# A change to a kernel

A Trainium2 kernel in Tile. Each change is traced through the code before it is run; then its result is given, and at the end why.

## The inputs

From the reference program:

~~~python
D_MODEL = 1024
BATCH = 1
SEQ = 512
DEPTH = 1
CHUNK = 64
Q_BLOCK = 128
SB_HEADS = 8
SB_HEAD_DIM = 64
SB_WIDTH = SB_HEADS * SB_HEAD_DIM
SSM_WIDTH = D_MODEL // 2
SSM_GROUP = 16
SSM_GROUPS = SSM_WIDTH // SSM_GROUP
SSM_STATE = 64
DT_MIN = 1e-3
DT_MAX = 1e-1
FFN_HIDDEN = ((8 * D_MODEL // 3 + 255) // 256) * 256
IN_SPLITS = (SB_WIDTH, 2 * SB_WIDTH, 3 * SB_WIDTH, 3 * SB_WIDTH + SSM_WIDTH,
             3 * SB_WIDTH + SSM_WIDTH + D_MODEL)
IN_COLS = 3 * SB_WIDTH + SSM_WIDTH + 2 * D_MODEL
N_MOD = 6
DEEPNORM_ALPHA = (2 * DEPTH) ** 0.25
DEEPNORM_BETA = (8 * DEPTH) ** -0.25
LN_EPS = 1e-5
kernel_name = "hybrid_sb_s5_deepnorm_adaln"
_first_inputs = setup_inputs
_narrow_inputs = setup_inputs
~~~

The reference program's inputs, by name, type and shape:

~~~text
x: float32 [1, 512, 1024]
c: float32 [1, 1024]
w_ada: float32 [1, 1024, 6144]
b_ada: float32 [1, 6144]
w_in: float32 [1, 1024, 4096]
w_sb_up: float32 [1, 512, 1024]
ssm_a_re: float32 [1, 32, 64]
ssm_a_im: float32 [1, 32, 64]
ssm_log_dt: float32 [1, 32]
ssm_b_re: float32 [1, 32, 64, 16]
ssm_b_im: float32 [1, 32, 64, 16]
ssm_c_re: float32 [1, 32, 16, 64]
ssm_c_im: float32 [1, 32, 16, 64]
ssm_d: float32 [1, 512]
w_glu: float32 [1, 512, 512]
b_glu: float32 [1, 512]
w_ssm_up: float32 [1, 512, 1024]
w_out: float32 [1, 1024, 1024]
ln1_g: float32 [1, 1024]
ln1_b: float32 [1, 1024]
w_ffn_in: float32 [1, 1024, 5632]
w_ffn_out: float32 [1, 2816, 1024]
ln2_g: float32 [1, 1024]
ln2_b: float32 [1, 1024]
~~~

## The kernel

This version passes the check below. Parts that the changes do not touch are left out, as marked.

~~~python
import math
from collections import deque
from contextlib import ExitStack, contextmanager
import numpy as np
import concourse.bacc as bacc
import concourse.bass as bass
import concourse.tile as tile
from concourse import mybir
from concourse.bass_utils import run_bass_kernel_spmd
from concourse.masks import make_identity
F32 = mybir.dt.float32
F32R = mybir.dt.float32r
I32 = mybir.dt.int32
AF = mybir.ActivationFunctionType
ALU = mybir.AluOpType
P = 128
S = 512
D = 1024
KC = D // P
NT = S // P
T = 4
NQ = 16
FH = 2816
NF = FH // P
ALPHA = 2.0 ** 0.25
EPS = 1e-5
BIG = 1e30
MAGIC = 1.5 * 2.0 ** 23
def _parts(x, bits):
    out = []
    for b in bits:
        m = 2.0 ** (b - 1 - math.floor(math.log2(abs(x))))
        out.append(math.floor(x * m) / m)
        x -= out[-1]
    return out + [float(np.float32(x))]
C1, C2, C3 = _parts(2 * math.pi, (8, 10))
C23 = float(np.float32(2 * math.pi - C1))
LN2A, LN2B = _parts(math.log(2.0), (14,))
NS = 53
NRAW = 8
NHI = 4
LATER = {**{("gate", i): 1 for i in range(9, 16)}, **{("up", i): 1 for i in range(4)}, ("out", 0): 1}
GPRE = 8
KEEP = 4
CUT = 3
PL = 5
TAIL = 256
ENG = "VGVVVGVGGGGVVGGG"
XE, BE, ME, HE = "VVVV", "VVVV", "VVAVAAAV", "VVVVVVVV"
LAST = 6
FIRST = 2
ND = (NF - FIRST) // 2
class Slots:
    def __init__(self, things):
        self.free = deque(things)
    def get(self):
        return self.free.popleft()
    def put(self, *things):
        self.free.extend(things)
def _build(tc, I, out):
    nc = tc.nc
    V, G = nc.vector, nc.gpsimd
    tt, ts, stt = V.tensor_tensor, V.tensor_scalar, V.scalar_tensor_tensor
    act, acopy = nc.scalar.activation, nc.scalar.copy
    cnt = [0]
    def nm(s):
        cnt[0] += 1
        return f"{s}_{cnt[0]}"
    names = ["first", "feed", "ssm", "qkv", "later", "attn", "gates", "mix", "ffn"]
    streams = {n: 100000 * (i + 1) for i, n in enumerate(names)}
    @contextmanager
    def prio(name):
        old = tc.cur_priority
        tc.cur_priority = streams[name]
        yield
        streams[name] = tc.cur_priority
        tc.cur_priority = old
    sig, lns = [], []
    @contextmanager
    def after(instrs):
        with ExitStack() as st:
            for i in instrs:
                st.enter_context(tc.issue_after(i.ins))
            yield
    def exp_table(instrs):
        with after(instrs):
            return nc.scalar.preload_act_table_set("natural_log_exp_and_others")
    const = tc.alloc_tile_pool(name="const", bufs=1)
    wp = tc.alloc_tile_pool(name="wp", bufs=2)
    psp = tc.alloc_tile_pool(name="psp", bufs=1, space=bass.MemoryType.PSUM)
    def ct(shape, s, dt=F32):
        return const.tile(shape, dt, tag=s, name=s)
    hbuf = [ct([P, KC, S], f"h{i}", F32R) for i in range(2)]
    hpairs = [[h[:, k, :] for h in hbuf] for k in range(KC)]
    places = deque(range(NS))
    tiles = {}
    def get(dt=F32):
        i = places.popleft()
        ap = const.tile([P, 512], dt, tag=f"s{i}", name=nm(f"s{i}"))
        tiles[id(ap)] = (i, ap)
        return ap
    def put(*aps):
        for ap in aps:
            places.append(tiles.pop(id(ap))[0])
    banks = [psp.tile([P, 512], F32, tag=f"b{i}", name=f"b{i}") for i in range(8)]
    def load(o, i):
        return tc.keep_in_program_order(nc.sync.dma_start(out=o, in_=i))
    def mm(o, lhsT, rhs, start, stop, **kw):
        return nc.tensor.matmul(o, lhsT, rhs, start=start, stop=stop, skip_group_check=True, **kw)
    def mm3(o, a, b, start, stop):
        r = mm(o, a[0], b[0], start, False)
        mm(o, a[0], b[1], False, False)
        mm(o, a[1], b[0], False, stop)
        return r
    def sub(dst, a, b, eng=V):
        return eng.tensor_tensor(dst, a, b, ALU.subtract)
    def lower(l, x, h, eng):
        if eng is None:
            act(l, x, AF.Copy, scale=-1.0)
            G.dma_start(out=l, in_=x, accum_op=ALU.add)
        else:
            sub(l, x, h, eng)
    def split(x, n=512, eng=V, keep=False):
        h, l = get(F32R), get(F32R)
        acopy(h[:, :n], x[:, :n])
        lower(l[:, :n], x[:, :n], h[:, :n], eng)
        if not keep:
            put(x)
        return h, l
    def unit(view, a, b, eng=V):
        with prio("feed"):
            raw = wp.tile([P, D], F32, tag="raw", name=nm("raw"), bufs=NRAW)
            load(raw.rearrange("p (a b) -> p a b", a=a), view)
            hi = wp.tile([P, D], F32R, tag="whi", name=nm("whi"), bufs=NHI)
            lo = wp.tile([P, D], F32R, tag="wlo", name=nm("wlo"), bufs=NHI)
            acopy(hi, raw)
            lower(lo, raw, hi, eng)
        return hi.rearrange("p (a b) -> p a b", a=a), lo.rearrange("p (a b) -> p a b", a=a)
    def slot_unit(view, a, b, eng=V):
        raw = wp.tile([P, D], F32, tag="raw", name=nm("raw"), bufs=NRAW)
        load(raw.rearrange("p (a b) -> p a b", a=a), view)
        return [split(raw[:, h * 512:(h + 1) * 512], 512, eng, keep=True) for h in range(2)]
    def bc(ap, shape, axes):
        for a in axes:
            ap = ap.unsqueeze(a)
        return ap.to_broadcast(shape)
    rows128 = lambda ap: ap.rearrange("(k p) n -> p k n", p=P)
    w_in, w_glu, w_up, w_sb = rows128(I["w_in"]), rows128(I["w_glu"]), rows128(I["w_ssm_up"]), rows128(I["w_sb_up"])
    w_o, w_f, w_d, w_ada = rows128(I["w_out"]), rows128(I["w_ffn_in"]), rows128(I["w_ffn_out"]), rows128(I["w_ada"])
    cv = ct([P, KC], "cv")
    bfm = ct([P, 48], "bfm")
    xs = [[get(), get()] for _ in range(NT)]
    spar_, sbc_ = get(), [get(), get()]
    spar = spar_[:, 0:64]
    with prio("first"):
        for i in range(NT):
            for j in range(2):
                load(xs[i][j], I["x"][i * P:(i + 1) * P, j * 512:(j + 1) * 512])
            if i == 1:
                load(cv, I["c_t"])
                load(bfm, I["b_ada_t"])
                load(spar, I["ssm_s"])
    nc.scalar.preload_act_table_set("natural_log_exp_and_others")
    ident = ct([P, P], "ident")
    make_identity(nc, ident)
    ones = ct([P, P], "ones")
    G.memset(ones, 1.0)
    cst = ct([P, 5], "cst")
    V.memset(cst[:, 0:1], 1.0)
    V.memset(cst[:, 1:2], EPS)
    V.memset(cst[:, 2:3], math.pi / 2)
    V.memset(cst[:, 3:4], -math.pi / 2)
    V.memset(cst[:, 4:5], 0.0)
    one_c, eps_c, hpi_c, nhpi_c, zero_c = (cst[:, i:i + 1] for i in range(5))
    ca = ct([P, KC], "ca")
    caz = ct([P, KC, 32], "caz")
    V.memset(caz, 0.0)
    act(ca, cv, AF.Exp, scale=-1.0)
    V.tensor_scalar_add(ca, ca, 1.0)
    V.reciprocal(ca, ca)
    V.tensor_mul(ca, ca, cv)
    V.tensor_copy(caz[:, :, 0:1], ca.unsqueeze(2))
    for j in (1, 4):
        V.tensor_scalar_add(bfm[:, j * 8:j * 8 + 8], bfm[:, j * 8:j * 8 + 8], 1.0)
    bview = bfm.rearrange("p (j k) -> p j k", j=6)
    def ada_acc(dst, src, n, init=None):
        m = D // n
        for k in range(KC):
            if k % m == 0:
                raw = wp.tile([P, D], F32, tag="raw", name=nm("ra"), bufs=NRAW).rearrange("p (k n) -> p k n", k=m)
                load(raw, src[:, k:k + m, :])
            r_ = raw[:, k % m, :]
            if k == 0 and init is None:
                ts(dst, r_, ca[:, 0:1], None, ALU.mult)
            else:
                stt(dst, r_, ca[:, k:k + 1], init if k == 0 else dst, ALU.mult, ALU.add)
    def ada_gate(j, i, dst):
        col = j * D + i * 256
        G.memset(dst, 0.0)
        load(dst[0:1, :], I["b_ada"][0:1, col:col + 256])
        ada_acc(dst, w_ada[:, :, col:col + 256], 256, dst)
    def ada_gate_pe(j, i, dst):
        col = j * D + i * 256
        G.memset(dst, 0.0)
        load(dst[0:1, :], I["b_ada"][0:1, col:col + 256])
        o = bk.get()
        for k0 in (0, 4):
            raw = wp.tile([P, D], F32, tag="raw", name=nm("ra"), bufs=NRAW).rearrange("p (k n) -> p k n", k=4)
            load(raw, w_ada[:, k0:k0 + 4, col:col + 256])
            for g in range(4):
                mm(o[32 * g:32 * g + 32, 0:256], caz[:, k0 + g, :], raw[:, g, :], k0 == 0, k0 == 4, tile_position=(0, 32 * g))
        tt(dst, o[:, 0:256], dst, ALU.add)
        bk.put(o)
    def bcast(name):
        g = []
        for i in range(2):
            x_ = get()
            load(x_, I[name][0:1, i * 512:(i + 1) * 512].partition_broadcast(P))
            g.append(x_)
        return g
    def norm_stats(halves, pre=()):
        st = wp.tile([P, 4, 6], F32, tag="st", name=nm("st"), bufs=4)
        mv = wp.tile([P, 4], F32, tag="mv", name=nm("mv"), bufs=8)
        for i, x in enumerate(halves):
            V.bn_stats(st[:, i, :], x)
        V.bn_aggr(mv[:, 0:2], st[:, 0:len(halves)].rearrange("p a b -> p (a b)"))
        with after(pre):
            act(mv[:, 2:3], mv[:, 1:2], AF.Ln, bias=eps_c)
            lns.append(act(mv[:, 2:3], mv[:, 2:3], AF.Exp, scale=-0.5))
        stt(mv[:, 3:4], mv[:, 0:1], -1.0, mv[:, 2:3], ALU.mult, ALU.mult)
        return mv[:, 0:1], mv[:, 2:3], mv[:, 3:4]
    def cols(slot, widths):
        o, r = 0, []
        for w in widths:
            r.append(slot[:, o:o + w])
            o += w
        assert o <= 512
        return r
    with prio("first"):
        stats = [norm_stats(x) for x in xs]
        for j in range(2):
            for i in range(NT):
                mu, rstd, nmr = stats[i]
                if j:
                    act(xs[i][j], xs[i][j], AF.Identity, bias=nmr, scale=rstd)
                else:
                    ts(xs[i][j], xs[i][j], mu, rstd, ALU.subtract, ALU.mult)
        pu, pq = banks[0:4], banks[4:6]
        hT = hpairs
    mods = {}
    ws_ = {}
    def prep(kc):
        with prio("first"):
            if kc < 2 or kc % 2 == 0:
                n = 1 if kc < 2 else 2
                raws = {}
                kk = KC // n
                for m in range(2):
                    for k in range(0, KC, kk):
                        raw = wp.tile([P, D], F32, tag=("whi", "wlo")[m], name=nm("wa"), bufs=NHI)
                        raws[k, m] = raw.rearrange("p (k n) -> p k n", n=n * P)
                for k in range(0, KC, step := kk // 2 if n == 1 else kk):
                    for m in range(2):
                        k1 = k - k % kk
                        load(raws[k1, m][:, k - k1:k - k1 + step], w_ada[:, k:k + step, m * D + kc * P:m * D + (kc + n) * P])
                pa = banks[6]
                nk = KC * n // 2
                for k in range(nk):
                    for g in range(4):
                        k_ = k if n == 2 else (g % 2) * nk + k
                        r = k_ % kk
                        mm(pa[32 * g:32 * g + 32, 0:P], caz[:, k_, :], raws[k_ - r, g // 2][:, r, g % n * P:g % n * P + P],
                           k == 0, k == nk - 1, tile_position=(0, 32 * g))
                ac = get()
# ... lines 275 to 294 left out
            for i in range(NT):
                nc.tensor.transpose(tp[:, i * P:(i + 1) * P], xs[i][kc // 4][:, (kc % 4) * P:(kc % 4 + 1) * P], ident)
            h = hT[kc]
            hf = get()
# ... lines 299 to 304 left out
            if kc % 4 == 3:
                put(*[x[kc // 4] for x in xs])
            ws_[kc] = wu_, wq_
    def ramp(kc):
        if kc + 1 < KC:
            prep(kc + 1)
        with prio("first"):
            (wu_, wq_), h = ws_.pop(kc), hT[kc]
            f, l = kc == 0, kc == KC - 1
            for m in range(T):
                tok = [a.rearrange("p (j l) -> p l j", l=T)[:, m, :] for a in h]
                mm3(pu[m], tok, wu_, f, l)
            for m in range(2):
                mm3(pq[m], [a[:, m * P:(m + 1) * P] for a in wq_], h, f, l)
            put(*wu_, *wq_)
# ... lines 320 to 322 left out
    def rounded(e, n, x, by, less=0.0):
        e.tensor_scalar(n, x, by, less, ALU.mult, ALU.subtract)
        e.tensor_scalar(n, n, MAGIC, MAGIC, ALU.add, ALU.subtract)
    def reduce_angle(e, p_, n, parts, less=0.125):
        rounded(e, n, p_, 1.0 / (2 * math.pi), less)
        for c in parts:
            e.scalar_tensor_tensor(p_, n, -c, p_, ALU.mult, ALU.add)
# ... lines 330 to 343 left out
    def sincos(sn, cs, a):
        for o, b in ((sn, nhpi_c), (cs, zero_c)):
            act(o, a, AF.Abs, bias=b)
            sins.append(act(o, o, AF.Sin, scale=-1.0, bias=hpi_c))
# ... lines 348 to 428 left out
    def fbank():
        fcnt[0] += 1
        return banks[6 + fcnt[0] % 2]
    def fm_one(view, h, K=KC, o=None, eng=V):
        w = unit(view, K, P, eng) if K == KC else view
        o = fbank() if o is None else o
        for kc in range(K):
            mm3(o, [x[:, kc, :] for x in w], h[kc], kc == 0, kc == K - 1)
        return o
    qT, kT, vT = ([get() for _ in range(4)] for _ in range(3))
    gm_acc, sf_acc = [], []
    gpre = [get() for _ in range(GPRE)]
    gs, gb = [], []
    def evac_q(p_, i, dst, scale):
        with prio("feed"):
            act(dst[i], p_, AF.Copy, scale=scale)
    U = [get() for _ in range(4)]
    with prio("first"):
        for l in range(T):
            for s in range(4):
                src = pu[l][:, s * P:(s + 1) * P].rearrange("p (q c) -> p q c", q=4)
                dst = U[s].rearrange("p (q l c) -> p q l c", q=4, l=T)[:, :, l, :]
                acopy(dst, src) if s % 2 else V.tensor_copy(dst, src)
    for m in range(2):
        evac_q(pq[m], m, qT, 0.125)
    bk = Slots(banks[0:6])
    sA, sB = slice(0, 64), slice(64, 128)
    def cmul_part(dst, x, y, z, w, op, nl, eng=V):
        a_, b_ = get(), get()
        a, b = (x_[:, :64 * nl].rearrange("p (q l c) -> p q l c", q=4, l=nl) for x_ in (a_, b_))
        eng.tensor_tensor(a, x, y, ALU.mult)
        eng.tensor_tensor(b, z, w, ALU.mult)
        eng.tensor_tensor(dst[sA][..., 0, :], a[sA], b[sA], op)
        eng.tensor_tensor(dst[sB][..., 1, :], a[sB], b[sB], op)
        put(a_, b_)
    def ssm_slice(s):
        q4 = slice(4 * s, 4 * s + 4)
        sn, cs = tabs[s]
        shb = [P, 4, T, 16]
        bl_ = [get(), get()]
        bl = [x.rearrange("p (q l g c) -> p q l g c", q=4, l=T, g=2) for x in bl_]
        for x in bl_:
            G.memset(x, 0.0)
        wr_, wi_ = bc(wbr[:, q4], shb, [3]), bc(wbi[:, q4], shb, [3])
        br_, bi_ = bc(b_re[:, q4], shb, [2]), bc(b_im[:, q4], shb, [2])
        cmul_part(bl[0], wr_, br_, wi_, bi_, ALU.subtract, T)
        cmul_part(bl[1], wr_, bi_, wi_, br_, ALU.add, T)
        LT = []
        for i in range(2):
            pt = bk.get()
            for q in range(4):
                nc.tensor.transpose(pt[:, q * P:(q + 1) * P], bl[i][:, q].rearrange("p l g c -> p (l g c)"), ident)
            LT.append(get())
            acopy(LT[i], pt)
            bk.put(pt)
        pt = bk.get()
        for q in range(4):
            nc.tensor.transpose(pt[:, q * P:(q + 1) * P], U[s][:, q * P:(q + 1) * P], ident)
        UT = get()
        acopy(UT, pt)
        bk.put(pt)
        put(U[s])
        shc = [P, 4, 5, 16]
        ce = []
        for i in range(2):
            x_ = wp.tile([P, D], F32, tag="raw", name=nm("ce"), bufs=NRAW)[:, 0:640]
            G.memset(x_, 0.0)
            ce.append(x_.rearrange("p (q l g c) -> p q l g c", q=4, l=5, g=2))
        l5 = [bc(x[:, q4, 0:5], shc, [3]) for x in (lre, lim, nre, nim)]
        cr_, ci_ = bc(c_re[:, q4], shc, [2]), bc(c_im[:, q4], shc, [2])
        cmul_part(ce[0], l5[0], cr_, l5[1], ci_, ALU.subtract, 5, G)
        cmul_part(ce[1], l5[3], cr_, l5[2], ci_, ALU.add, 5, G)
        pd = bk.get()
        bb = [get(), get()]
        for i in range(2):
            acopy(bb[i].rearrange("p (q l c) -> p q l c", q=4, l=T),
                  bc(bl[i][:, :, T - 1].rearrange("p q g c -> p q (g c)"), [P, 4, T, 32], [2]))
        put(*bl_)
        for q in range(4):
            for i in range(2):
                mm(pd[:, q * P:(q + 1) * P], bb[i][:, q * P:(q + 1) * P],
                   ce[i][:, q, 0:T].rearrange("p l g c -> p (l g c)"), i == 0 and q == 0, i == 1)
        put(*bb)
        Dm = get()
        G.memset(Dm, 0.0)
        D3 = as4(Dm)
        for l in range(T):
            rows = slice(32 * l, 32 * l + 32)
            acopy(D3[rows, :, 32 * l:P], as4(pd)[rows, :, 0:P - 32 * l])
        bk.put(pd)
        for q in range(4):
            stt(D3[:, q, :], ident, dsk[:, 4 * s + q:4 * s + q + 1], D3[:, q, :], ALU.mult, ALU.add)
        Sre, Sim = bk.get(), bk.get()
        for q in range(4):
            qs = slice(q * P, (q + 1) * P)
            mm(Sre[:, qs], LT[0][:, qs], UT[:, qs], q == 0, True)
            mm(Sim[:, qs], LT[1][:, qs], UT[:, qs], q == 0, True)
        put(*LT)
        rt = get()
        acopy(as4(rt), bc(mg[:, q4, 4], [P, 4, P], [2]))
        V.memset(as4(rt)[:, :, 0:1], 0.0)
        b1, b2, b3, b4 = (get() for _ in range(4))
        g1, g2, g3, g4 = b1, b2, b3, b4
        tt(g1, Sre, cs, ALU.mult)
        tt(g2, Sim, sn, ALU.mult)
        tt(g1, g1, g2, ALU.add)
        tt(g3, Sim, cs, ALU.mult)
        tt(g4, Sre, sn, ALU.mult)
        tt(g3, g3, g4, ALU.subtract)
        bk.put(Sre, Sim)
        V.tensor_tensor_scan(g2, rt, g1, 0.0, ALU.mult, ALU.add)
        V.tensor_tensor_scan(g4, rt, g3, 0.0, ALU.mult, ALU.add)
        xr, xi = get(), get()
        V.memset(as4(xr)[:, :, 0:1], 0.0)
        V.memset(as4(xi)[:, :, 0:1], 0.0)
# ... lines 544 to 550 left out
        py = bk.get()
        for q in range(4):
            qs = slice(q * P, (q + 1) * P)
            mm(py[:, qs], xr[:, qs], ce[0][:, q, 1:5].rearrange("p l g c -> p (l g c)"), q == 0, False)
            mm(py[:, qs], xi[:, qs], ce[1][:, q, 1:5].rearrange("p l g c -> p (l g c)"), False, False)
            mm(py[:, qs], UT[:, qs], Dm[:, qs], False, True)
        put(xr, xi, UT, Dm)
        y_ = get()
        acopy(y_.rearrange("p (l q c) -> p l q c", l=T, q=4), py.rearrange("p (q l c) -> p l q c", q=4, l=T))
        bk.put(py)
        return y_
    def qk_tile(i):
        o = fm_one(w_in[:, :, 256 + P * i:256 + P + P * i], hT, eng=None)
        if i < 2:
            evac_q(o, 2 + i, qT, 0.125)
        else:
            evac_q(o, i - 2, kT, 1.0)
    def v_tiles(i):
        us = [unit(w_in[:, k:k + 4, 1024 + 256 * i:1280 + 256 * i], 4, 256, None) for k in (0, 4)]
        for m2 in range(2):
            o = fbank()
            for m in range(2):
                tk = slice((2 * m2 + m) * P, (2 * m2 + m + 1) * P)
                for kc in range(KC):
                    mm3(o[:, m * 256:(m + 1) * 256], [a[:, tk] for a in hT[kc]],
                        [x[:, kc % 4, :] for x in us[kc // 4]], kc == 0 and m == 0, kc == KC - 1)
            with prio("feed"):
                for h in range(2):
                    acopy(vT[2 * i + h].rearrange("p (k c) -> p k c", k=NT)[:, 2 * m2:2 * m2 + 2, :],
                          o.rearrange("p (m c) -> p m c", m=2)[:, :, h * P:(h + 1) * P])
    def gate_w(i):
        col = (3072, 2048)[i // 8] + P * (i % 8)
        return w_in[:, :, col:col + P]
    glu_w = [w_glu[:, :, 128 * m:128 * m + 256] for m in (0, 2)]
    up_w = [[w[:, :, 256 * i:256 * i + 256] for w in (w_up, w_sb)] for i in range(4)]
    def gate_tile(i, eng):
        lst = (gs, gb)[i // 8]
        o = fm_one(gate_w(i), hT, eng=eng)
        with prio("feed"):
            g = gpre.pop(0) if gpre else get()
            acopy(g, o)
        lst.append(g)
    with prio("ssm"):
        ys = []
    dense = [lambda i=i: qk_tile(i) for i in range(6)] + [lambda i=i: v_tiles(i) for i in range(2)]
    for s in range(4):
        with prio("ssm"):
            ys.append(ssm_slice(s))
        with prio("qkv"):
            for f in dense[2 * s:2 * s + 2]:
                f()
    put(spar_, *sbc_, *spp)
    HALVES = [(0, [(384, [(0, 0, 256), (1, 256, 128)])]),
              (256, [(512, [(0, 0, 256), (1, 256, 256)]), (384, [(2, 0, 256), (3, 256, 128)])])]
    HEAD = slice(0, 64), slice(64, 128)
    attnT = []
    last_exp = []
    def half_head(a, q_, k_, kl, vs, at, q0, layout, Z):
        rows = HEAD[a]
        q2_, k2_ = q_[a], k_[a]
        first = lambda kb: max(q0, kb * P)
        loc = {kb: (i, o, w) for i, (n, bl) in enumerate(layout) for kb, o, w in bl}
        kbs = sorted(loc)
        for kb in kbs:
            i, o, w = loc[kb]
            ks, qs = slice(kb * P, kb * P + P), slice(first(kb), q0 + 256)
            oz = Z[i][:, o:o + w]
            mm(oz, k2_[:, ks], q2_[:, qs], o == 0, False)
            mm(oz, kl[a][:, ks], q2_[:, qs], False, False)
        twice = lambda x: x.unsqueeze(1).to_broadcast([P, 2, x.shape[-1]])
        blocks = [z.rearrange("p (b c) -> p b c", c=256) for z in Z]
        mm(blocks[-1][:, :, 0:P], bigI, twice(negtri), False, False)
        L = []
        for i, (n, bl) in enumerate(layout):
            e = get()
            ef = e[:, :n]
            ts(ef, Z[i][:, :n], 40.0, None, ALU.min)
            act(ef, ef, AF.Exp)
            act(ef, ef, AF.Ln, bias=one_c)
            tt(ef, Z[i][:, :n], ef, ALU.max)
            L.append(split(e, n))
        for i, (n, bl) in enumerate(layout):
            for l in L[i]:
                mm(Z[i][:, :n], negtri, l[:, :n], False, False)
        for p_ in range(2):
            last = L[-1][p_]
            if len(Z) > 1:
                mm(Z[0][:, 0:256], negones, L[0][p_][:, 256:512], False, False)
                mm(blocks[0], negones, twice(last[:, 0:256]), False, False)
                mm(blocks[0][:, :, P:256], negones, twice(last[:, 256:384]), False, p_ == 1)
            mm(Z[-1][:, P:256], negones, last[:, 256:384], False, p_ == 1)
        for l in L:
            put(*l)
        W = []
        for i, (n, bl) in enumerate(layout):
            e = get()
            last_exp.append(act(e[:, :n], Z[i][:, :n], AF.Exp))
            W.append(split(e, n, G))
        pa = Z[0][:, 0:256]
        for kb in kbs:
            i, o, w = loc[kb]
            vt = vs[a][:, kb * P:(kb + 1) * P]
# ... lines 653 to 660 left out
    def later(at):
        with prio("later"):
            for _ in range(LATER.get(at, 0)):
                i = len(pieces)
                pieces.append(at)
                if i % 2 == 0:
                    (gm_acc if i < 4 else sf_acc).append(get())
                if i < 4:
                    ada_gate(2, i, gm_acc[i // 2][:, i % 2 * 256:i % 2 * 256 + 256])
                    continue
                j = i - 4
                ada_acc(sf_acc[j // 2][:, j % 2 * 256:j % 2 * 256 + 256], w_ada[:, :, 3 * D + j * 256:3 * D + j * 256 + 256], 256)
# ... lines 673 to 708 left out
    with prio("mix"):
        for y_ in ys:
# ... lines 711 to 713 left out
            for l in range(T):
                nc.tensor.transpose(pt[:, l * P:(l + 1) * P], y_[:, l * P:(l + 1) * P], ident)
            x_ = get()
            acopy(x_.rearrange("p (j l) -> p l j", l=T), pt.rearrange("p (l j) -> p l j", l=T))
            bk.put(pt)
            put(y_)
            yT.append(x_)
    def sigmoid(o, i, **kw):
        with after(gelus + crit):
            sig.append(act(o, i, AF.Sigmoid, **kw))
# ... lines 724 to 801 left out
        def ln1_block(i):
            tk = slice(i * P, (i + 1) * P)
            z = []
            for h in range(2):
                p_ = po[i][h]
                z_ = get()
                tt(z_, p_, gmx[h], ALU.mult)
                bk.put(p_)
                if h:
                    (V, G)[XE[i] == "G"].tensor_tensor(z_, xr[i][h], z_, ALU.add)
                else:
                    stt(z_, xr[i][h], ALPHA, z_, ALU.mult, ALU.add)
                put(xr[i][h])
                z.append(z_)
            mu, rstd, nmr = norm_stats(z, [pre])
            act(z[1], z[1], AF.Identity, bias=nmr, scale=rstd)
            tt(z[1], z[1], l1g[1], ALU.mult)
            (V, G)[BE[i] == "G"].tensor_tensor(z[1], z[1], l1b[1], ALU.add)
            stt(z[0], z[0], mu, l1g[0], ALU.subtract, ALU.mult)
            stt(z[0], z[0], rstd, l1b[0], ALU.mult, ALU.add)
            x1.append(z)
            mu, rstd, nmr = norm_stats(z, [pre])
            for h in range(2):
                n1 = get()
                if h:
                    act(n1, z[h], AF.Identity, bias=nmr, scale=rstd)
                else:
                    ts(n1, z[h], rstd, nmr, ALU.mult, ALU.add)
                tp = bk.get()
                for k in range(4):
                    nc.tensor.transpose(tp[:, k * P:(k + 1) * P], n1[:, k * P:(k + 1) * P], ident)
                for k in range(4):
                    kc = 4 * h + k
                    ks = slice(k * P, (k + 1) * P)
                    if ME[2 * i + h] == "V":
                        ts(n1[:, ks], tp[:, ks], sfx[:, 1, kc:kc + 1], sfx[:, 0, kc:kc + 1], ALU.mult, ALU.add)
                    else:
                        act(n1[:, ks], tp[:, ks], AF.Identity, bias=sfx[:, 0, kc:kc + 1], scale=sfx[:, 1, kc:kc + 1])
                bk.put(tp)
                src = n1.rearrange("p (k n) -> p k n", k=4)
                hi, lo = (x[:, 4 * h:4 * h + 4, tk] for x in hbuf)
                acopy(hi, src)
                sub(lo, src, hi, (V, G)[HE[2 * i + h] == "G"])
                hf[h, i] = n1
        proj([0, 1])
        ps = bk.get()
        for j in range(16):
            mm(ps[:, j:j + 1], sf_acc[j // 4][:, j % 4 * P:j % 4 * P + P], ones[:, 0:1], j == 0, True)
        sfx = ct([P, 2, KC], "sfx")
        tt(sfx, ps[:, 0:16].rearrange("p (j k) -> p j k", j=2), bview[:, 3:5, :], ALU.add)
        bk.put(ps)
        put(*sf_acc)
        proj([2, 3])
        for x in mg2:
            put(*x)
        for k in range(KEEP):
            for x in wo[k]:
                put(*x)
        for i in range(NT):
            with prio("first"):
                ln1_block(i)
        put(*l1g, *l1b, *gmx)
    with prio("ffn"):
        first, wx = [], []
        for i in range(FIRST):
            for c in (0, FH):
                view = w_f[:, :, c + P * i:c + P * i + P]
                if len(first) < 2:
                    w = unit(view, KC, P, None)
                    w = [[x[:, k, :] for x in w] for k in range(KC)]
                else:
                    pair = slot_unit(view, KC, P, None)
                    wx += pair
                    w = [[x[:, k % 4 * P:k % 4 * P + P] for x in pair[k // 4]] for k in range(KC)]
                first.append(w)
        part = [get() for _ in range(FIRST)]
        def first_half(n0):
            ts_ = slice(n0, n0 + 256)
            for i in range(FIRST):
                o = bk.get()
                for c in range(2):
                    for kc in range(KC):
                        mm3(o[:, 256 * c:256 * c + 256], first[2 * i + c][kc], [x[:, ts_] for x in h2[kc]],
                            kc == 0 and c == 0, kc == KC - 1)
                g = part[i][:, ts_]
                with after(lns[-1:]):
                    act(g, o[:, 0:256], AF.Silu)
                tt(g, o[:, 256:512], g, ALU.mult)
                bk.put(o)
        half = lambda k0, n0: [[x[:, n0:n0 + 256] for x in h2[k]] for k in range(k0, k0 + 4)]
        def piece(dp, c, k0):
            with prio("feed"):
                raw = wp.tile([P, D], F32, tag="raw", name=nm("raw"), bufs=NRAW)
                col = c + P * (FIRST + 2 * dp)
                load(raw.rearrange("p (a b) -> p a b", a=4), w_f[:, k0:k0 + 4, col:col + 256])
            return raw
        def plus(x, y):
            with prio("feed"):
                r = wp.tile([P, D], F32, tag="raw", name=nm("raw"), bufs=NRAW)
                tt(r, x, y, ALU.add)
            return r
        def operand(x, eng=V):
            with prio("feed"):
                hi = wp.tile([P, D], F32R, tag="whi", name=nm("whi"), bufs=NHI)
                lo = wp.tile([P, D], F32R, tag="wlo", name=nm("wlo"), bufs=NHI)
                acopy(hi, x)
                lower(lo, x, hi, eng)
            return hi, lo
        def product(o, x, h, first, eng=V):
            w = operand(x, eng)
            for q in range(2):
                for k in range(4):
                    cs = slice(k * 256 + q * P, k * 256 + q * P + P)
                    mm3(o[:, q * 256:q * 256 + 256], [x_[:, cs] for x_ in w], h[k], first and q == 0 and k == 0, k == 3)
        def split_h(fs, scale=1.0):
            r = []
            for kp in range(2):
                h, l = get(F32R), get(F32R)
                held.extend((h, l))
                for j, f in enumerate(fs):
                    src = f.rearrange("p (k n) -> p k n", k=4)[:, 2 * kp:2 * kp + 2]
                    h_, l_ = (x.rearrange("p (k n) -> p k n", k=2)[:, :, j * P:(j + 1) * P] for x in (h, l))
                    act(h_, src, AF.Copy, scale=scale)
                    stt(l_, src, scale, h_, ALU.mult, ALU.subtract)
                r += [[x[:, k * 256:k * 256 + 256] for x in (h, l)] for k in range(2)]
            return r
        held = []
        def combine():
            hN, hM, hB, hD = [], [], [], []
            for j in range(2):
                n, m, t, u = (get() for _ in range(4))
                sub(n, hf[0, j], hf[0, j + 2])
                tt(m, hf[1, j + 2], n, ALU.add)
                sub(t, hf[1, j + 2], hf[0, j + 2])
                sub(u, m, hf[1, j])
                put(*(hf[h, i] for h in range(2) for i in (j, j + 2)))
                for l, x_ in zip((hN, hM, hB, hD), (n, m, t, u)):
                    l.append(x_)
            r = split_h(hN), split_h(hM, -1.0), split_h(hB), split_h(hD)
            put(*hN, *hM, *hB, *hD)
            return r
        dps = [{} for _ in range(ND)]
        silus = []
        def silu(x):
            with after(lns[-1:]):
                silus.append(act(x, x, AF.Silu))
        def p_x1(dp):
            d = dps[dp]
            d["a"], d["c"] = piece(dp, 0, 0), None
            d["X"], d["c1"] = bk.get(), get()
            product(d["X"], d["a"], half(0, 0), True, None if dp < 2 else V)
            acopy(d["c1"], d["X"])
        def p_b(dp):
            d = dps[dp]
            d["b"] = piece(dp, 0, 4)
            o = bk.get()
            product(o, d["b"], half(4, 0), True, None if dp < 2 else V)
            tt(d["c1"], o, d["c1"], ALU.add)
            bk.put(o)
            silu(d["c1"])
        gfx = [get(), get()]
        for j in range(4):
            ada_gate_pe(5, j, gfx[j // 2][:, j % 2 * 256:j % 2 * 256 + 256])
        for j in range(2):
            p_ = bk.get()
            mm(p_, ones, gfx[j], True, True)
            act(gfx[j], p_, AF.Identity, bias=one_c)
            bk.put(p_)
        first_half(0)
        for dp in range(2):
            p_x1(dp)
        for dp in range(2):
            p_b(dp)
        first_half(256)
        hN, hM, hB, hD = combine()
        for x in wx:
            put(*x)
        acts, spent = [], []
        for g in part:
            h_ = split(g)
            acts.append(lambda m, h_=h_: [x[:, m * P:(m + 1) * P] for x in h_])
            spent.append(list(h_))
        for dp in range(ND):
            d, nxt = dps[dp], 2 <= dp + 1 < ND
            c_, d_ = piece(dp, FH, 0), piece(dp, FH, 4)
            s1 = plus(c_, d_)
            s2 = plus(s1, d["a"])
            product(d["X"], s2, hM, False)
            v = get()
            acopy(v, d["X"])
            y = bk.get()
            product(y, s1, hN, True)
            product(d["X"], plus(d["a"], c_), hB, False)
            w = get()
            acopy(w, d["X"])
            tt(w, y, w, ALU.add)
            if nxt:
                p_x1(dp + 1)
            product(d["X"], d_, hD, False)
            stt(d["c1"], d["X"], -1.0, d["c1"], ALU.mult, ALU.mult)
            bk.put(d["X"])
            if nxt:
                p_b(dp + 1)
            product(y, plus(s2, d["b"]), half(4, 256), False)
            tt(v, y, v, ALU.add)
            bk.put(y)
            silu(v)
            stt(v, w, -1.0, v, ALU.mult, ALU.mult)
            put(w)
            d["f"] = d["c1"], v
        put(*held)
        def parts(dp):
            h_ = [split(f) for f in dps[dp]["f"]]
            for q in range(2):
                acts.append(lambda m, q=q: [x[:, q * 256 + m % 2 * P:q * 256 + m % 2 * P + P] for x in h_[m // 2]])
            spent.extend([[], [x for y in h_ for x in y]])
        with after(silus[-1:]):
            for m in range(NT):
                for h in range(2):
                    act(x1[m][h], x1[m][h], AF.Copy, scale=ALPHA)
        pf = [[bk.get(), bk.get()] for i in range(NT)]
        for kc in range(NF - LAST):
            if kc == len(acts):
                parts((kc - FIRST) // 2)
            w = unit(w_d[:, kc:kc + 1, :], 1, D)
            for m in range(NT):
                for h in range(2):
                    mm3(pf[m][h], acts[kc](m),
                        [x[:, 0, h * 512:(h + 1) * 512] for x in w], kc == 0, False)
            put(*spent[kc])
        l2g, l2b = bcast("ln2_g"), bcast("ln2_b")
        order, ws = [], {}
        for kc in range(NF - LAST, NF):
            if kc == len(acts):
                parts((kc - FIRST) // 2)
            view = w_d[:, kc:kc + 1, :]
            if kc < NF - NHI:
                ws[kc] = slot_unit(view, 1, D)
                order.append(kc)
            else:
                w = unit(view, 1, D)
                ws[kc] = [[x[:, 0, h * 512:(h + 1) * 512] for x in w] for h in range(2)]
                order.insert(kc - NF + NHI if kc < NF - 1 else LAST, kc)
        pre = exp_table(silus[-1:])
        zl, tail = get(), slice(512 - TAIL, 512)
        tt(zl[:, tail], pf[NT - 1][1][:, tail], gfx[1][:, tail], ALU.mult)
        tt(zl[:, tail], zl[:, tail], x1[NT - 1][1][:, tail], ALU.add)
        for m in range(NT):
            end = m == NT - 1
            z = [get(), zl if end else get()]
            pieces = [(0, 0, 512)] + ([(1, 0, 512 - TAIL), (1, 512 - TAIL, TAIL)] if end else [(1, 0, 512)])
            for h, c0, n in pieces:
                p_ = (pf[0][0] if c0 else pf[m][h])[:, c0:c0 + n]
                for kc in order:
                    mm3(p_, acts[kc](m),
                        [x[:, c0:c0 + n] for x in ws[kc][h]], c0 > 0 and kc == order[0], kc == order[-1])
            for h, c0, n in pieces:
                z_, p_ = z[h][:, c0:c0 + n], (pf[0][0] if c0 else pf[m][h])[:, c0:c0 + n]
                if c0:
                    tt(p_, p_, gfx[h][:, c0:c0 + n], ALU.mult)
                    tt(z_, p_, z_, ALU.add)
                else:
                    tt(z_, p_, gfx[h][:, c0:c0 + n], ALU.mult)
                    tt(z_, z_, x1[m][h][:, c0:c0 + n], ALU.add)
            mu, rstd, nmr = norm_stats([z[h][:, c0:c0 + n] for h, c0, n in pieces], [pre])
            if not end:
                for h in range(2):
                    act(z[h], z[h], AF.Identity, bias=nmr, scale=rstd)
                    tt(z[h], z[h], l2g[h], ALU.mult)
                    G.tensor_tensor(z[h], z[h], l2b[h], ALU.add)
# ... lines 1072 to 1083 left out
    psp.release()
    wp.release()
    const.release()
def _arrays(inputs):
# ... lines 1088 to 1092 left out
    dsk = np.tile(g["ssm_d"][0].reshape(NQ, 32).T, (T, 1))
    bc = [pairs(g["ssm_b_re"][0]), pairs(g["ssm_b_im"][0]),
          pairs(g["ssm_c_re"][0].transpose(0, 2, 1)), pairs(g["ssm_c_im"][0].transpose(0, 2, 1))]
    return {
        "x": c(g["x"][0]),
        "c_t": c(g["c"][0].reshape(KC, P).T),
# ... lines 1099 to 1116 left out
def kernel(**inputs):
    arrays = _arrays(inputs)
    nc = bacc.Bacc("TRN2", target_bir_lowering=False, num_devices=1)
    I = {n: nc.dram_tensor(n, a.shape, mybir.dt.from_np(a.dtype), kind="ExternalInput").ap() for n, a in arrays.items()}
    out = nc.dram_tensor("out", (S, D), F32, kind="ExternalOutput").ap()
    with tile.TileContext(nc, schedule_with_timeline_sim=True) as tc:
        _build(tc, I, out)
    r = run_bass_kernel_spmd(nc, [arrays], core_ids=[0])
    return r.results[0]["out"].reshape(1, S, D)
~~~

## The check

Each version is built for the chip and then run in the instruction-level simulator with its race detector on. The run must end, and the outputs must be finite and agree with the reference within bounds. A version can fail by a data race, a semaphore race, a deadlock, NaN or inf, wrong values, a read of memory that it has not written, or a refusal by the build. The simulator fills memory that was never written with NaN and refuses most reads of bytes that still belong to an earlier tile. Tile gives a tile its slot at its first write; tiles of one tag take their slots in the order in which the code first writes them, while other ready work may be reordered; a deadlock over slots is found when the kernel is built.

## Change 1, to the kernel above

~~~diff
--- before.py
+++ after.py
@@ -103,6 +103,20 @@
         for ap in aps:
             places.append(tiles.pop(id(ap))[0])
     banks = [psp.tile([P, 512], F32, tag=f"b{i}", name=f"b{i}") for i in range(8)]
+    pieces_of = {"w": deque(range(4)), "ra": deque([4, 5]), "ce": deque([6, 7])}
+    def piece_of(kind, name):
+        i = pieces_of[kind][0]
+        pieces_of[kind].rotate(-1)
+        return wp.tile([P, D], F32, tag=f"raw{i}", name=nm(name), bufs=1)
+    held_raw = {}
+    def raw_get():
+        i = raws.popleft()
+        x = wp.tile([P, D], F32, tag=f"raw{i}", name=nm("raw"), bufs=1)
+        held_raw[id(x)] = i, x
+        return x
+    def raw_put(*xs):
+        for x in xs:
+            raws.append(held_raw.pop(id(x))[0])
     def load(o, i):
         return tc.keep_in_program_order(nc.sync.dma_start(out=o, in_=i))
     def mm(o, lhsT, rhs, start, stop, **kw):
@@ -129,7 +143,7 @@
         return h, l
     def unit(view, a, b, eng=V):
         with prio("feed"):
-            raw = wp.tile([P, D], F32, tag="raw", name=nm("raw"), bufs=NRAW)
+            raw = piece_of("w", "raw")
             load(raw.rearrange("p (a b) -> p a b", a=a), view)
             hi = wp.tile([P, D], F32R, tag="whi", name=nm("whi"), bufs=NHI)
             lo = wp.tile([P, D], F32R, tag="wlo", name=nm("wlo"), bufs=NHI)
@@ -137,7 +151,7 @@
             lower(lo, raw, hi, eng)
         return hi.rearrange("p (a b) -> p a b", a=a), lo.rearrange("p (a b) -> p a b", a=a)
     def slot_unit(view, a, b, eng=V):
-        raw = wp.tile([P, D], F32, tag="raw", name=nm("raw"), bufs=NRAW)
+        raw = piece_of("w", "raw")
         load(raw.rearrange("p (a b) -> p a b", a=a), view)
         return [split(raw[:, h * 512:(h + 1) * 512], 512, eng, keep=True) for h in range(2)]
     def bc(ap, shape, axes):
@@ -187,7 +201,7 @@
         m = D // n
         for k in range(KC):
             if k % m == 0:
-                raw = wp.tile([P, D], F32, tag="raw", name=nm("ra"), bufs=NRAW).rearrange("p (k n) -> p k n", k=m)
+                raw = piece_of("ra", "ra").rearrange("p (k n) -> p k n", k=m)
                 load(raw, src[:, k:k + m, :])
             r_ = raw[:, k % m, :]
             if k == 0 and init is None:
@@ -205,10 +219,12 @@
         load(dst[0:1, :], I["b_ada"][0:1, col:col + 256])
         o = bk.get()
         for k0 in (0, 4):
-            raw = wp.tile([P, D], F32, tag="raw", name=nm("ra"), bufs=NRAW).rearrange("p (k n) -> p k n", k=4)
+            r_ = raw_get()
+            raw = r_.rearrange("p (k n) -> p k n", k=4)
             load(raw, w_ada[:, k0:k0 + 4, col:col + 256])
             for g in range(4):
                 mm(o[32 * g:32 * g + 32, 0:256], caz[:, k0 + g, :], raw[:, g, :], k0 == 0, k0 == 4, tile_position=(0, 32 * g))
+            raw_put(r_)
         tt(dst, o[:, 0:256], dst, ALU.add)
         bk.put(o)
     def bcast(name):
@@ -491,7 +507,7 @@
         shc = [P, 4, 5, 16]
         ce = []
         for i in range(2):
-            x_ = wp.tile([P, D], F32, tag="raw", name=nm("ce"), bufs=NRAW)[:, 0:640]
+            x_ = piece_of("ce", "ce")[:, 0:640]
             G.memset(x_, 0.0)
             ce.append(x_.rearrange("p (q l g c) -> p q l g c", q=4, l=5, g=2))
         l5 = [bc(x[:, q4, 0:5], shc, [3]) for x in (lre, lim, nre, nim)]
@@ -600,6 +616,7 @@
             for f in dense[2 * s:2 * s + 2]:
                 f()
     put(spar_, *sbc_, *spp)
+    pieces_of["w"].extend([6, 7])
     HALVES = [(0, [(384, [(0, 0, 256), (1, 256, 128)])]),
               (256, [(512, [(0, 0, 256), (1, 256, 256)]), (384, [(2, 0, 256), (3, 256, 128)])])]
     HEAD = slice(0, 64), slice(64, 128)
@@ -875,6 +892,7 @@
                     w = [[x[:, k % 4 * P:k % 4 * P + P] for x in pair[k // 4]] for k in range(KC)]
                 first.append(w)
         part = [get() for _ in range(FIRST)]
+        raws = deque([4, 5, *pieces_of["w"]])
         def first_half(n0):
             ts_ = slice(n0, n0 + 256)
             for i in range(FIRST):
@@ -891,13 +909,13 @@
         half = lambda k0, n0: [[x[:, n0:n0 + 256] for x in h2[k]] for k in range(k0, k0 + 4)]
         def piece(dp, c, k0):
             with prio("feed"):
-                raw = wp.tile([P, D], F32, tag="raw", name=nm("raw"), bufs=NRAW)
+                raw = raw_get()
                 col = c + P * (FIRST + 2 * dp)
                 load(raw.rearrange("p (a b) -> p a b", a=4), w_f[:, k0:k0 + 4, col:col + 256])
             return raw
         def plus(x, y):
             with prio("feed"):
-                r = wp.tile([P, D], F32, tag="raw", name=nm("raw"), bufs=NRAW)
+                r = raw_get()
                 tt(r, x, y, ALU.add)
             return r
         def operand(x, eng=V):
@@ -991,18 +1009,26 @@
             acopy(v, d["X"])
             y = bk.get()
             product(y, s1, hN, True)
-            product(d["X"], plus(d["a"], c_), hB, False)
+            raw_put(s1)
+            s3 = plus(d["a"], c_)
+            raw_put(d["a"], c_)
+            product(d["X"], s3, hB, False)
+            raw_put(s3)
             w = get()
             acopy(w, d["X"])
             tt(w, y, w, ALU.add)
             if nxt:
                 p_x1(dp + 1)
             product(d["X"], d_, hD, False)
+            raw_put(d_)
             stt(d["c1"], d["X"], -1.0, d["c1"], ALU.mult, ALU.mult)
             bk.put(d["X"])
             if nxt:
                 p_b(dp + 1)
-            product(y, plus(s2, d["b"]), half(4, 256), False)
+            s4 = plus(s2, d["b"])
+            raw_put(s2, d["b"])
+            product(y, s4, half(4, 256), False)
+            raw_put(s4)
             tt(v, y, v, ALU.add)
             bk.put(y)
             silu(v)
@@ -1019,6 +1045,7 @@
             for m in range(NT):
                 for h in range(2):
                     act(x1[m][h], x1[m][h], AF.Copy, scale=ALPHA)
+        pieces_of["w"] = raws
         pf = [[bk.get(), bk.get()] for i in range(NT)]
         for kc in range(NF - LAST):
             if kc == len(acts):
~~~

### Trace

1. The hunks in diff order.
 - Helpers: `piece_of` walks fixed index lists ("w" 0-3, "ra" 4-5, "ce" 6-7) and allocates tag `raw{i}`, `bufs=1`. `raw_get`/`raw_put` draw from and return to a deque `raws`.
 - `unit` and `slot_unit`: the staging tile comes from `piece_of("w", ...)`.
 - `ada_acc`: from `piece_of("ra", "ra")`.
 - `ada_gate_pe`: `raw_get()`, with `raw_put(r_)` after its four matmuls.
 - `ssm_slice`: the two `ce` tiles come from "ce".
 - After the four slices: `pieces_of["w"].extend([6, 7])`.
 - FFN: `raws = deque([4, 5, *pieces_of["w"]])`; `piece` and `plus` use `raw_get`.
 - The `dp` loop: puts for s1, a, c_, s3, d_, s2, b, s4, with new names s3 and s4.
 - Before `pf`: `pieces_of["w"] = raws`.

2. What can go wrong with a one-slot tag. A new tile of tag `raw{i}` waits at its first write until every accessor of the previous tile is finished. If an access of the old tile stands later in the code than the new tile's first write, the slot may never come free. If each last access precedes the next first write in code order, the earliest unissued instruction always finds its slot free, because first writes within a tag keep code order. The loads on `nc.sync` are kept in program order, which agrees with that. So it is enough that each tag has this one property.

3. Space. Before: 8 buffers of [128, 1024] F32, 4096 bytes per partition each, 32 KiB. After: 8 tags with one buffer each, also 32 KiB. Every printed `tag="raw"` allocation is replaced. Whether a left-out line still allocates that tag cannot be seen. Growth from the printed lines is zero.

4. `unit`. Reads of `raw` are `acopy(hi, raw)` and `lower(lo, raw, hi, eng)`, both inside the call; the caller gets only hi and lo. With `eng` None, `lower` ends in `G.dma_start(out=l, in_=x, accum_op=ALU.add)`, a tracked read that the release also waits for. Trip 1 takes raw0, trip 4 raw3, trip 5 raw0 again, whose old accesses all belong to trip 1. The `whi` slot that trip 1 needs waits on earlier matmuls, never on trip 5. `slot_unit` reads raw in two `split(..., keep=True)` calls, and `keep` stops `put` from looking up a slice. Both are closed by their own bodies.

5. `ada_acc` with n = 256: m = 4, so k = 0 takes raw4 and k = 4 takes raw5. `r_` for k = 0..3 reads raw4 only, and k = 4..7 reads raw5. The next call reuses raw4 after its last `stt` in code order. The chain through `dst` on VectorE points backward only.

6. `ce` tiles. Slice 0 takes raw6 and raw7, and the deque has rotated back, so slice 1 takes raw6 then raw7. The last printed reads are the `py` matmuls on `ce[0]` and `ce[1]`, which precede the return of `ssm_slice`; slice 1's `G.memset(x_, 0.0)` follows. Does anything written between the two `ce` memsets of one slice use "ce"? No, the two tags differ. Lines 544 to 550 are left out and are not guessed at. The memset covers columns 0-639, and the printed views span 4·5·2·16 = 640, so no unwritten column is read through them.

7. `extend([6, 7])` stands after the loop over s, so slice 3's `ce` reads precede any unit on raw6 or raw7. The "w" deque is then six distinct indices in some rotation. Could a `qkv` unit issued under another priority take raw6 early? No: calls traced before the extend were given indices 0-3 when traced.

8. Name binding. `raw_get` reads `raws` from `_build`; the assignment follows `part = ...`. The printed calls to `ada_gate_pe` and `p_x1` all come after it. `prep` has its own local `raws = {}`, which does not touch the closure. `piece` and `plus` return the very object that `raw_get` stored, so `held_raw.pop(id(x))` finds it; `ada_gate_pe` keeps `r_` apart from its rearranged view for that purpose. `held_raw` keeps x alive, so an id cannot be reused while it is held. A call in the left-out part of the mix section would be unseen.

9. Overlap of the two schemes. Between `raws = ...` and `pieces_of["w"] = raws`, does any `unit` or `slot_unit` run with a stale list? The printed code there calls `ada_gate_pe`, `piece`, `plus`, `operand`, `product`, `split`, `combine`; `operand` uses only `whi` and `wlo`. The four unit/slot_unit calls for `first` precede the assignment. Nothing takes an index twice.

10. Counting `raws`, eight free. `ada_gate_pe` makes eight get/put pairs and never holds more than one; the put follows the matmuls that read the tile. Then p_x1(0), p_x1(1), p_b(0), p_b(1) hold a0, a1, b0, b1: four held.
 - dp = 0, `nxt` False: c_ and d_ make six, s1 seven, s2 eight, deque empty. `raw_put(s1)` comes before `s3 = plus(...)`: seven, then eight. Puts of a0 and c_: six. s3: five. d_: four. s4: five. s2 and b0: three. s4: two, namely a1 and b1.
 - dp = 1, `nxt` True: 2, 4, then 6 with s1 and s2; five, then six with s3; four; three; p_x1(2) makes four; d_ back to three; p_b(2) four; s4 five; then three; two, a2 and b2.
 - dp = 5 starts and ends at two in the same way.
 - dp = 9: ND = 10 and `nxt` is False; it ends at zero held.
 The peak is exactly eight, so `popleft` never meets an empty deque.

11. Last uses against puts. s1: read by s2's `plus` and by `product(y, s1, ...)`, put after both. a: read by p_x1, s2 and s3, put after s3. c_: s1 and s3, put after s3. d_: s1 and `product(d["X"], d_, ...)`, put after. s2: product with hM, then s4, put after s4. b: p_b, then s4, put after s4. s3 and s4: put after their products, whose `operand` reads are already traced. At dp = 0, s3 takes the slot s1 gave back, and s1's readers all stand earlier. The property of step 2 holds throughout.

12. Tail. At `pieces_of["w"] = raws` all eight are back, so `piece_of` rotates over eight one-slot tags. `w_d` units read raw only inside their own calls, as in step 4. `raw_get` is not called afterwards.

13. Values and ordering. The sums s3 and s4 keep the operands of the nested calls; only their naming moved. Tile generates the waits for slot reuse, including the accumulating DMA's read. Operand shapes, engines and dtypes are unchanged, so no hardware rule is newly engaged.

14. Weighing. The riskiest new access is s3's first write at dp = 0 with all eight places taken; `raw_put(s1)` after `product(y, s1, hN, True)` closes it. No fault shows on the printed lines; the remaining risk lies in left-out uses of the old tag or of `ada_gate_pe`. The forecast is that the version passes.

Verdict before the run: it passes the check (chance of passing: 91 in 100).

### Result

The version passed the check. It also gave the right result on a Trainium2 chip.

## Why change 1 passed

A near version deadlocked:

~~~text
DeadlockException: Deadlock detected!
Tile raw_794_4954 (needed by I-4955, InstDMACopy from kernel.py::112) is waiting for a slot of tag 'raw6' of pool 'wp' (bufs=1); all of that tag's slots are held by raw_742_4555.
Tile raw_785_4859 (needed by I-4860, InstTensorTensor from kernel.py::908) is waiting for a slot of tag 'raw4' of pool 'wp' (bufs=1); all of that tag's slots are held by raw_734_4489.
Tile raw_791_4921 (needed by I-4922, InstTensorTensor from kernel.py::908) is waiting for a slot of tag 'raw5' of pool 'wp' (bufs=1); all of that tag's slots are held by raw_738_4522.
[cut]
~~~

From that version to this one (the hunks that bear on the fault; 2 others are left out):

~~~diff
--- before.py
+++ after.py
@@ -109,4 +109,13 @@
         pieces_of[kind].rotate(-1)
         return wp.tile([P, D], F32, tag=f"raw{i}", name=nm(name), bufs=1)
+    held_raw = {}
+    def raw_get():
+        i = raws.popleft()
+        x = wp.tile([P, D], F32, tag=f"raw{i}", name=nm("raw"), bufs=1)
+        held_raw[id(x)] = i, x
+        return x
+    def raw_put(*xs):
+        for x in xs:
+            raws.append(held_raw.pop(id(x))[0])
     def load(o, i):
         return tc.keep_in_program_order(nc.sync.dma_start(out=o, in_=i))
@@ -868,5 +879,4 @@
                 ln1_block(i)
         put(*l1g, *l1b, *gmx)
-    pieces_of["w"] = pieces_of["ra"] = deque(range(NRAW))
     with prio("ffn"):
         first, wx = [], []
@@ -883,4 +893,5 @@
                 first.append(w)
         part = [get() for _ in range(FIRST)]
+        raws = deque([4, 5, *pieces_of["w"]])
         def first_half(n0):
             ts_ = slice(n0, n0 + 256)
@@ -899,5 +910,5 @@
         def piece(dp, c, k0):
             with prio("feed"):
-                raw = piece_of("w", "raw")
+                raw = raw_get()
                 col = c + P * (FIRST + 2 * dp)
                 load(raw.rearrange("p (a b) -> p a b", a=4), w_f[:, k0:k0 + 4, col:col + 256])
@@ -905,5 +916,5 @@
         def plus(x, y):
             with prio("feed"):
-                r = piece_of("w", "raw")
+                r = raw_get()
                 tt(r, x, y, ALU.add)
             return r
@@ -999,5 +1010,9 @@
             y = bk.get()
             product(y, s1, hN, True)
-            product(d["X"], plus(d["a"], c_), hB, False)
+            raw_put(s1)
+            s3 = plus(d["a"], c_)
+            raw_put(d["a"], c_)
+            product(d["X"], s3, hB, False)
+            raw_put(s3)
             w = get()
             acopy(w, d["X"])
@@ -1006,9 +1021,13 @@
                 p_x1(dp + 1)
             product(d["X"], d_, hD, False)
+            raw_put(d_)
             stt(d["c1"], d["X"], -1.0, d["c1"], ALU.mult, ALU.mult)
             bk.put(d["X"])
             if nxt:
                 p_b(dp + 1)
-            product(y, plus(s2, d["b"]), half(4, 256), False)
+            s4 = plus(s2, d["b"])
+            raw_put(s2, d["b"])
+            product(y, s4, half(4, 256), False)
+            raw_put(s4)
             tt(v, y, v, ALU.add)
             bk.put(y)
~~~

The riskiest place is the FFN `dp` loop, where pieces live for unequal spans. At `dp` = 0 a0, a1, b0, b1, `c_`, `d_`, `s1`, `s2` fill all eight one-slot tags. `s3 = plus(d["a"], c_)` then needs a ninth tile. Here `raw_put(s1)`, after `product(y, s1, hN, True)`, makes s1's place the only free one, and all s1's readers stand earlier in the code.

The near version took places by strict rotation, `piece_of("w", "raw")`. Its rotation began at raw0; four weight units and eight `ada_gate_pe` tiles, taken to draw on the same deque (that hunk is not printed), bring it to raw4. So a0, a1, b0, b1 hold raw4 to raw7, `c_`, `d_`, `s1`, `s2` take raw0 to raw3, and the ninth tile takes raw4 again. That matches raw_785 waiting for raw4 held by raw_734: the add reads a0 and must first get a0's slot. Likely raw_791 is `plus(s2, d["b"])` wanting a1's raw5, and raw_794 the next `c_` wanting b0's raw6. The message names tags and holders, not these variables.

The rule, from the check's text and the message: with `bufs=1`, the old tile's last access must not be the new tile's first write or wait for it, directly or through other work.

The trace in hindsight. Steps 10 and 11 decided it: the peak of eight, then each put after its tile's last reader. The recount holds: six after `c_` and `d_` at `dp` = 0, eight with `s2`, seven after `raw_put(s1)`, eight with `s3`, two at the end; zero after `dp` = 9. Steps 3, 6 and 8 leave open left-out uses of the old tag, lines 544 to 550, and calls in the mix section; the passing run settles that none of them breaks this version.

To carry over. When a rotating tile pool is split into one-slot tags, list the lifetimes in code order and check that each tag's next first write comes strictly after the old tile's last reader, including the instruction that itself writes the new tile.
